# A change to a kernel

A Trainium2 kernel in Tile for eight cores. Each change is traced through the code before it is run; then its result is given, and at the end why.

## The inputs

From the reference program:

~~~python
D_MODEL = 1024
BATCH = 1
SEQ = 1024
DEPTH = 1
CHUNK = 64
Q_BLOCK = 128
DA_HEADS = 8
DA_HEAD_DIM = D_MODEL // (2 * DA_HEADS)
DA_WIDTH = DA_HEADS * 2 * DA_HEAD_DIM
ML_HEADS = 8
ML_WIDTH = D_MODEL
ML_HEAD_DIM = ML_WIDTH // ML_HEADS
CONV_K = 4
N_BUCKETS = 32
MAX_DISTANCE = 128
NORM_EPS = 1e-6
SUBLN_EPS = 1e-5
HEAD_LN_EPS = 1e-5
NEG_INF = -1e30
IN_SIZES = (DA_WIDTH, DA_WIDTH, DA_WIDTH, DA_WIDTH,
            ML_WIDTH, ML_WIDTH, ML_WIDTH, ML_WIDTH, ML_WIDTH,
            ML_HEADS, ML_HEADS, D_MODEL, D_MODEL)
D_IN = 4 * DA_WIDTH + 5 * ML_WIDTH + 2 * ML_HEADS + 2 * D_MODEL
kernel_name = "hybrid_diffattn_mlstm_gated_block"
_drawn_inputs = setup_float32
def setup_float32(seed: int = 0) -> dict:
    key = jax.random.key(0)
    ks = jax.random.split(key, 18)
    b_if = jnp.stack([
        _normal(ks[8], (DEPTH, ML_HEADS), 0.1),
        jnp.linspace(3.0, 6.0, ML_HEADS, dtype=jnp.float32)[None, :] + _normal(ks[9], (DEPTH, ML_HEADS), 0.1),
    ], axis=1)
    return {
        "x": _normal(ks[0], (BATCH, SEQ, D_MODEL), 1.0),
        "norm_w": 1.0 + _normal(ks[1], (DEPTH, D_MODEL), 0.02),
        "w_in": _normal(ks[2], (DEPTH, D_MODEL, D_IN), D_MODEL ** -0.5),
        "lam": _normal(ks[3], (DEPTH, 4, DA_HEAD_DIM), 0.1),
        "subln_w": 1.0 + _normal(ks[4], (DEPTH, 2 * DA_HEAD_DIM), 0.02),
        "rel_bias": _normal(ks[5], (N_BUCKETS, DA_HEADS), 0.1),
        "conv_w": _normal(ks[6], (DEPTH, 2, CONV_K, ML_WIDTH), CONV_K ** -0.5),
        "conv_b": _normal(ks[7], (DEPTH, 2, ML_WIDTH), 0.02),
        "b_if": b_if,
        "mh_w": 1.0 + _normal(ks[10], (DEPTH, ML_WIDTH), 0.02),
        "b_gate": _normal(ks[11], (DEPTH, 2, D_MODEL), 0.02),
        "w_pa": _normal(ks[12], (DEPTH, DA_WIDTH, D_MODEL), DA_WIDTH ** -0.5),
        "w_pm": _normal(ks[13], (DEPTH, ML_WIDTH, D_MODEL), ML_WIDTH ** -0.5),
        "w_out": _normal(ks[14], (DEPTH, D_MODEL, D_MODEL), D_MODEL ** -0.5),
        "norm_final": 1.0 + _normal(ks[15], (D_MODEL,), 0.02),
    }
def setup_float32(seed=0):
    import zlib
    import numpy as np
    out = dict(_drawn_inputs(seed))
    spreads = {}
    factors = {'norm_w': 4.098,
     'lam': 8.0,
     'subln_w': 28.683,
     'rel_bias': 3.353,
     'conv_b': 64.0,
     'mh_w': 37.419,
     'b_gate': 8.0,
     'norm_final': 8.171}
    for name, (base, spread) in spreads.items():
        noise = np.random.default_rng([zlib.crc32(name.encode()), seed]).standard_normal(out[name].shape)
        drawn = base * np.exp(spread * noise) if base else spread * noise
        out[name] = jnp.asarray(drawn.astype(out[name].dtype))
    for name, factor in factors.items():
        out[name] = (out[name] * factor).astype(out[name].dtype)
    return out
def setup_inputs():
    return {k: jnp.asarray(v).astype(jnp.bfloat16) for k, v in setup_float32(0).items()}
~~~

## The kernel

This version passes the check below. Parts that the changes do not touch are left out, as marked.

~~~python
import math
import ml_dtypes
import numpy as np
import concourse.bass as bass
from concourse import mybir
from concourse.kernels.custom_comms.mesh import tile_mesh_allgather_device, tile_mesh_alltoall_device
ALL = ("core_a", "core_b", "hbm")
GROUPS = [list(range(8))]
BF = mybir.dt.bfloat16
F16 = mybir.dt.float16
F32 = mybir.dt.float32
ALU = mybir.AluOpType
# ... lines 13 to 49 left out
def kernel(tc, ins, outs):
# ... lines 51 to 61 left out
    with es:
        cp = es.enter_context(tc.sbuf_pool(name="cp", bufs=1))
        wk = es.enter_context(tc.sbuf_pool(name="wk", bufs=2))
        sm = es.enter_context(tc.sbuf_pool(name="sm", bufs=3))
        dp = es.enter_context(tc.tile_pool(name="dp", bufs=1, space=bass.MemoryType.DRAM))
        pL = es.enter_context(tc.psum_pool(name="pL", bufs=2))
        pP = es.enter_context(tc.psum_pool(name="pP", bufs=2))
        pT = es.enter_context(tc.psum_pool(name="pT", bufs=2))
# ... lines 70 to 77 stand in the diff
        wv = cp.tile([128, 8, 272], BF, name="wv", tag="wv")
        cb = cp.tile([128, 256], BF, name="cb")
        oh_t = cp.tile([32, 384], BF, name="oh_t")
        e16 = cp.tile([128, 128], F16, name="e16")
        cf = cp.tile([128, 512], F32, name="cf")
        ident, J, oh = cb[:, 0:128], cb[:, 128:256], oh_t[:]
        id32, tri32, nmask, pair = cf[:, 0:128], cf[:, 128:256], cf[:, 256:384], cf[:, 384:512]
        ET = mybir.EngineType
        wm = cp.tile([128, 512], BF, name="wm", tag="yos")
# ... lines 87 to 99 left out
        nc.sync.dma_start(out=xb[0][:, 0:1, :], in_=xr[:, 0:1, :])
# ... lines 101 to 104 left out
        nc.sync.dma_start(out=xb[0][:, 1:2, :], in_=xr[:, 1:2, :])
        sv = cp.tile([22, 128], BF, name="sv")
        nc.scalar.dma_start(out=sv[0:8, :], in_=ins["norm_w"][0].rearrange("(k p) -> k p", p=128))
        nc.sync.dma_start(out=xb[0][:, 2:4, :], in_=xr[:, 2:4, :])
# ... lines 109 to 112 left out
        nc.sync.dma_start(out=xs1[:], in_=x[0, bass.ds(512 + pid * 64, 64), :])
        def wload(dst, sec_off):
            nc.sync.dma_start(out=dst, in_=wr[:, :, bass.ds(sec_off + pid * 128, 128)])
        wload(W["daq"][:], 0)
        wload(W["dak"][:], 1024)
        tp = pP.tile([1, 384], F32, tag="proj")
# ... lines 119 to 124 left out
        wload(wv[:, :, 0:128], 2048)
        nc.sync.dma_start(out=td[:], in_=ts[:])
        wload(wv[:, :, 128:256], 6144)
        nc.sync.dma_start(out=wv[:, :, 256:272], in_=wr[:, :, 9216:9232])
# ... lines 129 to 132 left out
        wload(W["daz"][:], 3072)
# ... lines 134 to 138 left out
        wload(W["mlq"][:], 4096)
# ... lines 140 to 144 left out
        wload(W["mlk"][:], 5120)
        wload(W["mlo"][:], 7168)
        W["mlz"] = cp.tile([128, 8, 128], BF, name="w_mlz", tag="w_mlz")
        wload(W["mlz"][:], 8192)
# ... lines 149 to 157 left out
            cs_ = slice(512 * c2, 512 * c2 + 512)
            nc.sync.dma_start(out=nfb[ps_, :], in_=ins["norm_final"][cs_].partition_broadcast(64))
            for h in range(2):
                nc.sync.dma_start(out=xo[ps_, h, :], in_=x[0, bass.ds(h * 512 + pid * 64, 64), cs_])
        svp = pT.tile([128, 22], BF, tag="tr")
        nc.tensor.transpose(svp[:, 0:8], sv[0:8, :], ident[0:8, 0:8])
# ... lines 164 to 170 stand in the diff
        ss = cp.tile([128, 8], F32, name="ss")
        rs = cp.tile([128, 8], F32, name="rs")
        def x_sq(b):
            junk = wk.tile([128, 1024], BF, tag="aT")
            nc.scalar.activation(out=junk[:], in_=xb[0][:, b, :], func=ACT.Square, accum_out=ss[:, b:b + 1])
            nc.gpsimd.tensor_scalar(out=rs[:, b:b + 1], in0=ss[:, b:b + 1], scalar1=1.0 / 1024, scalar2=1e-6, op0=ALU.mult, op1=ALU.add)
            nc.gpsimd.tensor_tensor(out=rs[:, b:b + 1], in0=rs[:, b:b + 1], in1=nh[:, 0:1], op=ALU.pow)
        dgs = cp.tile([128, 5, 128], F16, name="dgs")
        def x_dg(b):
            nc.vector.tensor_scalar(out=dgs[:, b, :], in0=e16[:], scalar1=rs[:, b:b + 1], scalar2=None, op0=ALU.mult)
        def x_tr(b):
            tr = pL.tile([128, 8, 128], F32, tag="L", name="xt%d" % b)
            for k in range(8):
                nc.tensor.matmul(tr[:, k, :], lhsT=xb[0][:, b, k * 128:(k + 1) * 128], rhs=dgs[:, b, :], start=True, stop=True)
            return tr[:]
        def x_out(b, tr):
            nc.vector.tensor_tensor(out=xT[:, :, b * 128:(b + 1) * 128], in0=tr, in1=nwb, op=ALU.mult)
        def x1_sq():
            junk = wk.tile([128, 1024], BF, tag="aT")
            nc.scalar.activation(out=junk[0:64, :], in_=xs1[:], func=ACT.Square, accum_out=ss[0:64, 4:5])
            nc.gpsimd.tensor_scalar(out=rs[0:64, 4:5], in0=ss[0:64, 4:5], scalar1=1.0 / 1024, scalar2=1e-6, op0=ALU.mult, op1=ALU.add)
            nc.gpsimd.tensor_tensor(out=rs[0:64, 4:5], in0=rs[0:64, 4:5], in1=nh[0:64, 0:1], op=ALU.pow)
            nc.vector.tensor_scalar(out=dgs[0:64, 4, 0:64], in0=e16[0:64, 0:64], scalar1=rs[0:64, 4:5], scalar2=None, op0=ALU.mult)
        def x1_tr():
            tr = pT.tile([128, 8, 64], F32, tag="tr", name="xt4")
            for k in range(8):
                nc.tensor.matmul(tr[:, k, :], lhsT=xs1[:, k * 128:(k + 1) * 128], rhs=dgs[0:64, 4, 0:64], start=True, stop=True)
            nc.vector.tensor_tensor(out=x1m[:], in0=tr[:], in1=svt[:].unsqueeze(2).broadcast_to([128, 8, 64]), op=ALU.mult)
        def xcols(k, lo, hi):
            if lo < 512:
                return xT[:, k, lo:hi]
            return x1[:, k, lo - 512:hi - 512]
        PIN = {ET.Pool, ET.DVE, ET.Activation, ET.PE}
        with tc.manual_schedule(engines=PIN):
# ... lines 205 to 221 left out
        def projT(wt, half):
            ps = pP.tile([128, 512], F32, tag="proj")
            for k in range(8):
                nc.tensor.matmul(ps[:], lhsT=wt[:, k, :], rhs=xcols(k, half * 512, half * 512 + 512), start=(k == 0), stop=(k == 7))
            return ps
        HS = [slice(0, 512), slice(512, 1024)]
        qT = cp.tile([128, 1024], F16, name="qT")
        kT = cp.tile([128, 1024], F16, name="kT")
        vda = cp.tile([128, 8, 128], BF, name="vda")
        vml = cp.tile([128, 8, 129], BF, name="vml")
        nc.gpsimd.memset(vml[:, :, 128:129], 1.0)
        ifr = cp.tile([128, 8, 16], F32, name="ifr")
        def proj_qk(hf):
            pq = pP.tile([128, 512], F32, tag="proj", name="pq%d" % hf)
            pk = pP.tile([128, 512], F32, tag="proj", name="pk%d" % hf)
            pcs = (slice(0, 128), slice(128, 256), slice(256, 512)) if hf == 0 else (slice(0, 512),)
            for cs in pcs:
                xs = slice(512 * hf + cs.start, 512 * hf + cs.stop)
                for n, ps in (("daq", pq), ("dak", pk)):
                    for k in range(8):
                        nc.tensor.matmul(ps[:, cs], lhsT=W[n][:, k, :], rhs=xcols(k, xs.start, xs.stop), start=(k == 0), stop=(k == 7))
            nc.scalar.mul(qT[:, HS[hf]], pq[:], 0.125)
            nc.vector.tensor_copy(out=kT[:, HS[hf]], in_=pk[:])
        def proj_q(hf):
            pq = projT(W["daq"], hf)
            nc.scalar.mul(qT[:, HS[hf]], pq[:], 0.125)
        def proj_k(hf):
            pk = projT(W["dak"], hf)
            nc.vector.tensor_copy(out=kT[:, HS[hf]], in_=pk[:])
        def proj_v(hf, lo=0, hi=4):
            for b in range(4 * hf + lo, 4 * hf + hi):
                ps = pP.tile([128, 272], F32, tag="proj")
# ... lines 254 to 261 stand in the diff
            if ps is None:
                ps = projT(W[wname], hf)
            th = wk.tile([128, 512], F32, tag="th")
            nc.scalar.activation(out=th[:], in_=ps[:], func=ACT.Tanh, scale=0.5)
            nc.vector.scalar_tensor_tensor(out=sz[:, HS[hf]], in0=th[:], scalar=1.0, in1=ps[:], op0=ALU.add, op1=ALU.mult)
        with tc.manual_schedule(engines=PIN):
# ... lines 268 to 272 left out
            nc.vector.tensor_reduce(out=ls[:], in_=lp[:], axis=AX.X, op=ALU.add)
# ... lines 274 to 279 left out
        sw_ = cp.tile([128, 22], F32, name="sw_")
        nc.vector.tensor_copy(out=sw_[:], in_=svq[:])
        subw = cp.tile([128, 1], F32, name="subw")
        nc.gpsimd.tensor_scalar(out=subw[:], in0=sw_[:, 8:9], scalar1=0.4, scalar2=0.0, op0=ALU.mult, op1=ALU.add)
        mhw = cp.tile([128, 1], F32, name="mhw")
        nc.gpsimd.tensor_scalar(out=mhw[:], in0=sw_[:, 9:10], scalar1=0.25, scalar2=0.0, op0=ALU.mult, op1=ALU.add)
        hcb = cp.tile([128, 2], F32, name="hcb")
        nc.gpsimd.tensor_scalar(out=hcb[:], in0=sw_[:, 20:22], scalar1=0.5, scalar2=0.0, op0=ALU.mult, op1=ALU.add)
        hbg = cp.tile([128, 2], F32, name="hbg")
        nc.gpsimd.tensor_scalar(out=hbg[:], in0=sw_[:, 10:12], scalar1=0.5, scalar2=0.0, op0=ALU.mult, op1=ALU.add)
        yaT = cp.tile([128, 8, 128], BF, name="yaT")
        ssA = cp.tile([128, 8], F32, name="ssA")
        la = cp.tile([128, 8], F32, name="la")
        yos = {}
        def da_block(i):
# ... lines 295 to 301 left out
            for c0 in range(0, nk, 512):
                cw = min(512, nk - c0)
                for p in range(2):
                    pr = slice(64 * p, 64 * p + 64)
                    nc.tensor.matmul(Ls[p][:, c0:c0 + cw], lhsT=qT[pr, i * 128:(i + 1) * 128], rhs=kT[pr, c0:c0 + cw], start=True, stop=False, skip_group_check=True)
# ... lines 307 to 313 left out
            for p in range(2):
                if i >= 4:
                    nc.vector.tensor_reduce(out=nm[:, p:p + 1], in_=Ls[p][:, 0:nk], axis=AX.X, op=ALU.max, negate=True)
                pt = wk.tile([128, 1024], BF, tag="P%d" % p)
                l1 = sm.tile([128, 1], F32, tag="l1")
                lt = la[:, i:i + 1] if p == 0 else l1[:]
                nc.scalar.activation(out=pt[:, 0:nk], in_=Ls[p][:, 0:nk], func=ACT.Exp, bias=nm[:, p:p + 1], accum_out=lt)
                P.append(pt)
                l.append(lt)
            yield
# ... lines 324 to 326 left out
            at = wk.tile([128, 1024], BF, tag="attn")
            nc.vector.scalar_tensor_tensor(out=at[:, 0:nk], in0=P[1][:, 0:nk], scalar=cc[:, 0:1], in1=P[0][:, 0:nk], op0=ALU.mult, op1=ALU.add)
            yield
# ... lines 330 to 332 left out
            aT = wk.tile([128, 8, 128], BF, tag="aT")
            nc.scalar.copy(out=aT[:, 0:i + 1, :], in_=tr[:, 0:i + 1, :])
            yield
            yo = pT.tile([128, 128], F32, tag="tr")
            for kb in range(i + 1):
                nc.tensor.matmul(yo[:], lhsT=aT[:, kb, :], rhs=vda[:, kb, :], start=(kb == 0), stop=(kb == i))
# ... lines 339 to 345 stand in the diff
            el = sm.tile([128, 4], F32, tag="el")
            nc.vector.scalar_tensor_tensor(out=el[:, 0:nb], in0=la[:, bsl], scalar=1.28e-3, in1=la[:, bsl], op0=ALU.mult, op1=ALU.mult)
            nc.vector.tensor_tensor(out=el[:, 0:nb], in0=el[:, 0:nb], in1=ssA[:, bsl], op=ALU.add)
            nc.vector.tensor_scalar(out=el[:, 0:nb], in0=el[:, 0:nb], scalar1=1.0 / 128, scalar2=None, op0=ALU.mult)
            nc.gpsimd.tensor_tensor(out=el[:, 0:nb], in0=el[:, 0:nb], in1=nh[:, 0:nb], op=ALU.pow)
            yield
            yt = pT.tile([128, 4, 128], BF, tag="tr")
            for j in range(nb):
                yn = wk.tile([128, 128], BF, tag="yn")
                nc.scalar.activation(out=yn[:], in_=yos[b0 // 4][:, j0 + j, :], func=ACT.Copy, scale=el[:, j:j + 1])
                nc.tensor.transpose(yt[:, j, :], yn[:], ident)
            nc.vector.scalar_tensor_tensor(out=yaT[:, bsl, :], in0=yt[:, 0:nb, :], scalar=subw[:, 0:1], in1=szA[:, b0 * 128:(b0 + nb) * 128].rearrange("p (b t) -> p b t", t=128), op0=ALU.mult, op1=ALU.mult)
        def exchange(src, w, dt, nm):
            dst = cp.tile([128, 8, w], dt, name=nm)
            tile_mesh_alltoall_device(tc, dst[:], src, replica_groups=GROUPS, stream=nm)
            return dst
        yaR, ymR, gR = {}, {}, {}
        G = {}
        def ml_gates():
            ifb = cp.tile([128, 8, 16], F32, name="ifb")
            nc.gpsimd.tensor_tensor(out=ifb[:], in0=ifr[:], in1=bif[:].unsqueeze(1).broadcast_to([128, 8, 16]), op=ALU.add)
            nc.gpsimd.tensor_tensor(out=ifb[:], in0=ifb[:], in1=selt[:].unsqueeze(1).broadcast_to([128, 8, 16]), op=ALU.mult)
            g2 = cp.tile([128, 8, 2], F32, name="g2")
            nc.vector.tensor_reduce(out=g2[:], in_=ifb[:].rearrange("p b (g h) -> p b g h", g=2), axis=AX.X, op=ALU.add)
            ig, fg = g2[:, :, 0], g2[:, :, 1]
            ab = cp.tile([128, 8], F32, name="ab")
# ... lines 372 to 377 stand in the diff
            zz = cp.tile([128, 8], F32, name="zz")
            nc.gpsimd.memset(zz[:], 0.0)
            nc.gpsimd.memset(lfx[:, 0:1], 0.0)
            nc.vector.tensor_tensor_scan(out=lfx[:, 1:8], data0=lf[:, 0:7], data1=zz[:, 0:7], initial=0.0, op0=ALU.add, op1=ALU.add)
            ones32 = cp.tile([128, 128], F32, name="ones32")
            nc.gpsimd.memset(ones32[:], 1.0)
            Bp = pT.tile([128, 8], F32, tag="tr")
            nc.tensor.matmul(Bp[:], lhsT=tri32, rhs=lf[:], start=True, stop=False)
            nc.tensor.matmul(Bp[:], lhsT=ones32[:], rhs=lfx[:], start=False, stop=True)
            Bs = cp.tile([128, 8], F32, name="Bs")
            nc.vector.tensor_copy(out=Bs[:], in_=Bp[:])
            a_ = cp.tile([128, 8], F32, name="a_")
            nc.vector.tensor_tensor(out=a_[:], in0=ig, in1=Bs[:], op=ALU.subtract)
            ah = cp.tile([128, 3, 8], BF, name="ah")
            ar = cp.tile([128, 2, 8], F32, name="ar")
            nc.vector.tensor_copy(out=ah[:, 0, :], in_=a_[:])
            nc.vector.tensor_tensor(out=ar[:, 0, :], in0=a_[:], in1=ah[:, 0, :], op=ALU.subtract)
            nc.vector.tensor_copy(out=ah[:, 1, :], in_=ar[:, 0, :])
            nc.vector.tensor_tensor(out=ar[:, 1, :], in0=ar[:, 0, :], in1=ah[:, 1, :], op=ALU.subtract)
            nc.vector.tensor_copy(out=ah[:, 2, :], in_=ar[:, 1, :])
            G.update(Bs=Bs, a_=a_, ah=ah)
        def ml_gates2():
            Bs, a_, ah = G["Bs"], G["a_"], G["ah"]
            zb = cp.tile([128, 512], BF, name="zb")
            nc.gpsimd.memset(zb[:], 0.0)
            Mbc = cp.tile([128, 1024], F32, name="Mbc")
            for hf in range(2):
                ap_ = pL.tile([128, 4, 128], F32, tag="L", name="ap%d" % hf)
                for b in range(4):
# ... lines 407 to 412 stand in the diff
                nc.tensor.transpose(Mcp[:, b:b + 1], Mr[:, b * 128:(b + 1) * 128], id32[0:1, 0:1])
            emt = cp.tile([128, 8], F32, name="emt")
            nc.vector.tensor_tensor(out=emt[:], in0=Mcp[:], in1=Bs[:], op=ALU.add)
            nc.scalar.activation(out=emt[:], in_=emt[:], func=ACT.Exp, scale=-1.0)
            Mb3 = Mbc[:].rearrange("p (b t) -> p b t", t=128)
            ac = cp.tile([128, 8], F32, name="ac")
            nc.gpsimd.tensor_scalar(out=ac[:], in0=a_[:], scalar1=1.0, scalar2=math.log(0.25 * 128 ** -0.5), op0=ALU.mult, op1=ALU.add)
            wsx = cp.tile([128, 8], F32, name="wsx")
            nc.gpsimd.tensor_tensor(out=wsx[:], in0=ac[:], in1=Mb3[:, :, 127], op=ALU.subtract)
            nc.scalar.activation(out=wsx[:], in_=wsx[:], func=ACT.Exp)
            dec = cp.tile([128, 8], F32, name="dec")
            nc.gpsimd.tensor_tensor(out=dec[:, 1:8], in0=Mb3[:, 0:7, 127], in1=Mb3[:, 1:8, 127], op=ALU.subtract)
            nc.scalar.activation(out=dec[:, 1:8], in_=dec[:, 1:8], func=ACT.Exp)
            Mm = cp.tile([128, 8, 128], F32, name="Mm", tag="Mm")
            for hf in range(2):
                nc.gpsimd.tensor_tensor(out=Mm[:, 4 * hf:4 * hf + 4, :], in0=Mb3[:, 4 * hf:4 * hf + 4, :], in1=nmask.unsqueeze(1).broadcast_to([128, 4, 128]), op=ALU.add)
            G.update(emt=emt, Mb3=Mb3, ac=ac, wsx=wsx, dec=dec, Mm=Mm)
        raws = {n: cp.tile([128, 1027], F16, name="raw" + n) for n in ("mlq", "mlk")}
        sil = {n: cp.tile([128, 1024], BF, name="sil" + n) for n in ("mlq", "mlk")}
        for n in raws:
            nc.gpsimd.memset(raws[n][:, 0:3], 0.0)
        cbr = cp.tile([1, 256], BF, name="cbr")
        for j in range(2):
            nc.sync.dma_start(out=cbr[:, j * 128:(j + 1) * 128], in_=ins["conv_b"][0, j:j + 1, :])
        ones1 = cp.tile([1, 512], BF, name="ones1")
        nc.gpsimd.memset(ones1[:], 1.0)
# ... lines 439 to 479 stand in the diff
        kw = cp.tile([128, 8, 128], BF, name="kw")
        qe = cp.tile([128, 8, 128], BF, name="qe")
        we = cp.tile([128, 8, 128], BF, name="we")
        sw = we
        oz = szM
        Cs = cp.tile([128, 129], F32, name="Cs")
        ymT = cp.tile([128, 8, 128], BF, name="ymT")
        carry = {}
        def ml_front(hf):
            mq, mk = sil["mlq"], sil["mlk"]
            bl = list(range(4 * hf, 4 * hf + 4))
            bsl = slice(4 * hf, 4 * hf + 4)
            Mb3 = G["Mb3"]
            for b in bl:
# ... lines 494 to 499 stand in the diff
            nc.vector.tensor_tensor(out=kw[:, bsl, :], in0=tr[:], in1=G["wsx"][:, bsl].unsqueeze(2).broadcast_to([128, 4, 128]), op=ALU.mult)
            sp = pT.tile([128, 4, 128], F32, tag="tr")
            for j, b in enumerate(bl):
                bs = slice(b * 128, (b + 1) * 128)
                nc.tensor.matmul(sp[:, j, :], lhsT=mk[:, bs], rhs=mq[:, bs], start=True, stop=True)
            nc.vector.tensor_tensor(out=sw[:, bsl, :], in0=sp[:], in1=we[:, bsl, :], op=ALU.mult)
            lo = max(1, 4 * hf)
# ... lines 507 to 519 stand in the diff
            for j in range(4):
                b = 4 * hf + j
                pr_, tg = (pT, "tr") if hf == 0 else (pL, "L")
                hp = pr_.tile([128, 129], F32, tag=tg, name="hp%d" % b)
                nc.tensor.matmul(hp[:], lhsT=sw[:, b, :], rhs=vml[:, b, :], start=True, stop=(b == 0))
                if b > 0:
                    nc.tensor.matmul(hp[:], lhsT=qe[:, b, :], rhs=carry["C"][:], start=False, stop=True)
                if b < 7:
                    up = pr_.tile([128, 129], F32, tag=tg, name="up%d" % b)
                    nc.tensor.matmul(up[:], lhsT=kw[:, b, :], rhs=vml[:, b, :], start=True, stop=True)
                    if b == 0:
                        nc.vector.tensor_copy(out=Cs[:], in_=up[:])
                    else:
                        nc.vector.scalar_tensor_tensor(out=Cs[:], in0=Cs[:], scalar=G["dec"][:, b:b + 1], in1=up[:], op0=ALU.mult, op1=ALU.add)
                    Cb = wk.tile([128, 129], BF, tag="Cb")
                    nc.vector.tensor_copy(out=Cb[:], in_=Cs[:])
                    carry["C"] = Cb
                nc.scalar.copy(out=hs[:, j, :], in_=hp[:])
                nc.vector.bn_stats(out=bst[:, j, :], in_=hs[:, j, 0:128])
                nc.vector.bn_aggr(out=mv[:, j, :], in_=bst[:, j, :])
                yield
            d2 = cp.tile([128, 4], F32, name="d2%d" % hf)
            nc.scalar.activation(out=d2[:], in_=hs[:, :, 128], func=ACT.Abs)
            nc.vector.tensor_tensor(out=d2[:], in0=d2[:], in1=G["emt"][:, bsl], op=ALU.max)
            nc.vector.tensor_scalar(out=d2[:], in0=d2[:], scalar1=1e18, scalar2=1e-5 ** 0.5, op0=ALU.min, op1=ALU.mult)
            nc.vector.tensor_tensor(out=d2[:], in0=d2[:], in1=d2[:], op=ALU.mult)
            nc.vector.tensor_tensor(out=d2[:], in0=d2[:], in1=mv[:, :, 1], op=ALU.add)
            nc.gpsimd.tensor_tensor(out=d2[:], in0=d2[:], in1=nh[:, 0:4], op=ALU.pow)
            nmr = cp.tile([128, 4], F32, name="nmr%d" % hf)
            nc.vector.scalar_tensor_tensor(out=nmr[:], in0=mv[:, :, 0], scalar=-1.0, in1=d2[:], op0=ALU.mult, op1=ALU.mult)
            yield
            yt = pr_.tile([128, 4, 128], BF, tag=tg, name="ymt%d" % hf)
            for j in range(4):
                hn = wk.tile([128, 128], BF, tag="yn")
                nc.scalar.activation(out=hn[:], in_=hs[:, j, 0:128], func=ACT.Identity, scale=d2[:, j:j + 1], bias=nmr[:, j:j + 1])
                nc.tensor.transpose(yt[:, j, :], hn[:], ident)
            nc.vector.scalar_tensor_tensor(out=ymT[:, bsl, :], in0=yt[:], scalar=mhw[:, 0:1], in1=oz[:, HS[hf]].rearrange("p (b t) -> p b t", t=128), op0=ALU.mult, op1=ALU.mult)
        def send_y(hf):
            bsl = slice(4 * hf, 4 * hf + 4)
            v = lambda t: t[:, bsl, :].rearrange("p b t -> p (b t)").rearrange("p (s r) -> p s r", r=64)
            return v
        def load_gates():
            for n, o, off in (("ga", "daq", 9232), ("gm", "dak", 10256)):
# ... lines 563 to 569 stand in the diff
                    nc.tensor.matmul(ps[:], lhsT=W[n][:, k, :], rhs=xcols(k, 512 * hf, 512 * hf + 512), start=(k == 0), stop=(k == 7))
                    if k % 2 == 1 and k < 7:
                        yield
                nc.scalar.activation(out=gT[:, :, g * 64:(g + 1) * 64], in_=ps[:].rearrange("p (s r) -> p s r", r=64), func=ACT.Tanh, scale=0.5, bias=hbg[:, g:g + 1])
                if g == 0:
                    yield
            gR[hf] = exchange(gT[:], 128, F16, "gR%d" % hf)
            yield
        TM, MT = {}, {}
        def out_first(hf, g):
            wt, yR = ((wpa, yaR), (wpm, ymR))[g]
            t = wk.tile([128, 8, 64], F32, tag="accmlk")
            TM[hf] = t
            for q in range(2):
                qs = slice(4 * q, 4 * q + 4)
                pp = pP.tile([128, 4, 64], F32, tag="proj", name="pf%d%d" % (hf, q))
                for c in range(4 * q, 4 * q + 4):
                    for k in range(8):
                        nc.tensor.matmul(pp[:, c - 4 * q, :], lhsT=wt[:, k, c * 128:(c + 1) * 128], rhs=yR[hf][:, k, :], start=(k == 0), stop=(k == 7))
                    if c % 4 < 3:
                        yield
                nc.vector.scalar_tensor_tensor(out=t[:, qs, :], in0=gR[hf][:, qs, g * 64:(g + 1) * 64], scalar=1.0, in1=pp[:], op0=ALU.add, op1=ALU.mult)
                yield
        def out_second(hf, g):
            wt, yR = ((wpa, yaR), (wpm, ymR))[g]
            tm = TM[hf]
            ta = wk.tile([128, 8, 64], F32, tag="accmlq")
            mT = wk.tile([128, 8, 64], BF, tag="P0")
            for q in range(2):
                qs = slice(4 * q, 4 * q + 4)
                pp = pL.tile([128, 4, 64], F32, tag="L", name="pa%d%d" % (hf, q))
                for c in range(4 * q, 4 * q + 4):
                    for k in range(8):
                        nc.tensor.matmul(pp[:, c - 4 * q, :], lhsT=wt[:, k, c * 128:(c + 1) * 128], rhs=yR[hf][:, k, :], start=(k == 0), stop=(k == 7))
                    if c % 4 < 3:
                        yield
                nc.vector.scalar_tensor_tensor(out=ta[:, qs, :], in0=gR[hf][:, qs, g * 64:(g + 1) * 64], scalar=1.0, in1=pp[:], op0=ALU.add, op1=ALU.mult)
                nc.vector.tensor_tensor(out=mT[:, qs, :], in0=ta[:, qs, :], in1=tm[:, qs, :], op=ALU.add)
                MT[hf] = mT
                yield
        def out_stage(hf):
            mT = MT[hf]
            po = pP.tile([128, 512], F32, tag="proj", name="po%d" % hf)
            for k in range(8):
                for c2 in range(2):
                    nc.tensor.matmul(po[64 * c2:64 * c2 + 64, :], lhsT=mT[:, k, :], rhs=wo[:, k, HS[c2]], start=(k == 0), stop=(k == 7))
            hres = wk.tile([128, 512], F32, tag="tmq")
            fs = sm.tile([128, 2], F32, tag="fs")
            jf = wk.tile([128, 512], BF, tag="aT")
            QS = [slice(0, 256), slice(256, 512)]
            for q in range(2):
                nc.vector.scalar_tensor_tensor(out=hres[:, QS[q]], in0=po[:, QS[q]], scalar=0.5, in1=xo[:, hf, QS[q]], op0=ALU.mult, op1=ALU.add)
                nc.scalar.activation(out=jf[:, QS[q]], in_=hres[:, QS[q]], func=ACT.Square, accum_out=fs[:, q:q + 1])
            yield
            fp = pT.tile([128, 1], F32, tag="tr")
            for q in range(2):
                nc.tensor.matmul(fp[:], lhsT=pair, rhs=fs[:, q:q + 1], start=(q == 0), stop=(q == 1))
            f2 = sm.tile([128, 1], F32, tag="f2")
            nc.vector.tensor_scalar(out=f2[:], in0=fp[:], scalar1=1.0 / 1024, scalar2=1e-6, op0=ALU.mult, op1=ALU.add)
            nc.gpsimd.tensor_tensor(out=f2[:], in0=f2[:], in1=nh[:, 0:1], op=ALU.pow)
            orow = out[0, HS[hf], :].rearrange("(R r) c -> r R c", r=64)
# ... lines 631 to 637 stand in the diff
                    (nc.sync if hf == 0 or c2 == 0 else nc.scalar).dma_start(out=orow[:, :, co:co + 256], in_=oall[64 * c2:64 * c2 + 64, :, :])
# ... lines 639 to 645 stand in the diff
        with tc.manual_schedule(engines=PIN):
            step(0)
            proj_v(0, 0, 1)
            step(1)
            proj_v(0, 1, 2)
            step(0)
            proj_v(0, 2, 3)
            step(0, 1, 2)
            proj_v(0, 3, 4)
            step(1, 2, 0)
            pz = projT(W["daz"], 0)
            step(2, 1)
            thz = wk.tile([128, 512], F32, tag="th")
            nc.scalar.activation(out=thz[:], in_=pz[:], func=ACT.Tanh, scale=0.5)
            step(3)
            nc.vector.scalar_tensor_tensor(out=szA[:, HS[0]], in0=thz[:], scalar=1.0, in1=pz[:], op0=ALU.add, op1=ALU.mult)
            proj_q(1)
# ... lines 663 to 696 stand in the diff
        o0, m1 = out_stage(0), out_first(1, 1)
        next(o0)
        with tc.manual_schedule(engines={ET.PE, ET.DVE}):
            for _ in range(5):
                next(m1)
            run(o0)
            run(m1)
            run(out_second(1, 0))
            run(out_stage(1))
~~~

## The check

Each version is built for the chip and then run in the instruction-level simulator with its race detector on. The run must end, and the outputs must be finite and agree with the reference within bounds. A version can fail by a data race, a semaphore race, a deadlock, NaN or inf, wrong values, a read of memory that it has not written, or a refusal by the build. The simulator fills memory that was never written with NaN and refuses most reads of bytes that still belong to an earlier tile. Tile gives a tile its slot at its first write; tiles of one tag take their slots in the order in which the code first writes them, while other ready work may be reordered; a deadlock over slots is found when the kernel is built.

## Change 1, to the kernel above

~~~diff
--- before.py
+++ after.py
@@ -70,8 +70,8 @@
         es.enter_context(tc.manual_schedule(engines={mybir.EngineType.SP}))
         xr = x[0].rearrange("(b p) d -> p b d", p=128)
         wr = w_in[0].rearrange("(k p) c -> p k c", p=128)
-        xb = [cp.tile([128, 4, 1024], BF, name="xb0")]
-        xs1 = cp.tile([64, 1024], BF, name="xs1")
+        xb = [cp.tile([128, 4, 1024], BF, name="xb0", tag="xb0")]
+        xs1 = cp.tile([64, 1024], BF, name="xs1", tag="xs1")
         W = {}
         for n in ("daq", "dak", "mlq", "mlk", "daz", "mlo"):
             W[n] = cp.tile([128, 8, 128], BF, name="w_" + n, tag="w_" + n)
@@ -164,7 +164,7 @@
         svt = cp.tile([128, 8], F32, name="svt")
         nc.vector.tensor_copy(out=svt[:], in_=svp[:, 0:8])
         nwb = svt[:].unsqueeze(2).broadcast_to([128, 8, 128])
-        xT = cp.tile([128, 8, 512], F16, name="xT")
+        xT = cp.tile([128, 8, 512], F16, name="xT", tag="xT")
         x1m = cp.tile([128, 8, 64], F16, name="x1m")
         x1 = cp.tile([128, 8, 512], F16, name="x1")
         x1v = x1[:].rearrange("p k (R r) -> p k R r", r=64)
@@ -254,8 +254,9 @@
                 for k in range(8):
                     nc.tensor.matmul(ps[:], lhsT=xcols(k, b * 128, b * 128 + 128), rhs=wv[:, k, :], start=(k == 0), stop=(k == 7))
                 nc.vector.tensor_copy(out=ifr[:, b, :], in_=ps[:, 256:272])
-                nc.scalar.copy(out=vda[:, b, :], in_=ps[:, 0:128])
-                nc.scalar.copy(out=vml[:, b, 0:128], in_=ps[:, 128:256])
+                cpy = nc.scalar.copy if hf == 0 else nc.vector.tensor_copy
+                cpy(out=vda[:, b, :], in_=ps[:, 0:128])
+                cpy(out=vml[:, b, 0:128], in_=ps[:, 128:256])
         szA = cp.tile([128, 1024], BF, name="szA")
         szM = cp.tile([128, 1024], BF, name="szM")
         def silu_part(sz, wname, hf, ps=None):
@@ -339,7 +340,7 @@
             jk = wk.tile([128, 128], BF, tag="jk")
             nc.scalar.activation(out=jk[:], in_=yo[:], func=ACT.Square, accum_out=ssA[:, i:i + 1])
             if i % 4 == 0:
-                yos[i // 4] = cp.tile([128, 4, 128], F32, name="yos%d" % (i // 4), tag="yos")
+                yos[i // 4] = cp.tile([128, 4, 128], F32, name="yos%d" % (i // 4), tag=("yos", "yos1")[i // 4])
             nc.scalar.copy(out=yos[i // 4][:, i % 4, :], in_=yo[:])
         def da_norm(b0, nb):
             bsl, j0 = slice(b0, b0 + nb), b0 % 4
@@ -372,6 +373,7 @@
             nc.scalar.activation(out=ab[:], in_=fg, func=ACT.Abs)
             nc.scalar.activation(out=ab[:], in_=ab[:], func=ACT.Exp, scale=-1.0)
             nc.scalar.activation(out=ab[:], in_=ab[:], func=ACT.Ln, bias=1.0)
+            yield
             lf = cp.tile([128, 8], F32, name="lf")
             nc.vector.scalar_tensor_tensor(out=lf[:], in0=fg, scalar=0.0, in1=ab[:], op0=ALU.min, op1=ALU.subtract)
             lfx = cp.tile([128, 8], F32, name="lfx")
@@ -407,6 +409,7 @@
                     for j in range(3):
                         nc.tensor.matmul(ap_[:, b, :], lhsT=ah[:, j, 4 * hf + b:4 * hf + b + 1].broadcast_to([128, 128]), rhs=ident, start=(j == 0), stop=(j == 2))
                 nc.vector.tensor_tensor_scan(out=Mbc[:, HS[hf]], data0=ap_[:].rearrange("p b t -> p (b t)"), data1=zb[:], initial=(0.0 if hf == 0 else Mbc[:, 511:512]), op0=ALU.max, op1=ALU.max)
+            yield
             Mr = Mbc[0:1, :]
             Mcp = pT.tile([128, 8], F32, tag="tr")
             for b in range(8):
@@ -439,41 +442,16 @@
         cdg = cp.tile([128, 8, 128], F16, name="cdg")
         for j in range(8):
             nc.gpsimd.tensor_scalar(out=cdg[:, j, :], in0=e16[:], scalar1=sw_[:, 12 + j:13 + j], scalar2=0.0, op0=ALU.mult, op1=ALU.add)
-        def conv_silu(n, base, hf, eng):
+        def conv_silu(n, hf):
             raw = raws[n]
+            t = 0 if n == "mlq" else 1
             ps = projT(W[n], hf)
             (nc.vector.tensor_copy if hf == 0 else nc.scalar.copy)(out=raw[:, 3 + hf * 512:3 + hf * 512 + 512], in_=ps[:])
-            t = 0 if n == "mlq" else 1
-            rw = [raw[:, j + hf * 512:j + hf * 512 + 512] for j in range(4)]
-            tap = [sw_[:, base + j:base + j + 1] for j in range(4)]
-            cbias = sw_[:, 20 + t:21 + t]
-            if eng == "pe":
-                acc = pP.tile([128, 512], F32, tag="proj")
-                if hf == 1:
-                    nc.tensor.matmul(acc[:], lhsT=cbr[:, t * 128:(t + 1) * 128], rhs=ones1[:], start=True, stop=False)
-                for j in range(4):
-                    nc.tensor.matmul(acc[:], lhsT=cdg[:, 4 * t + j, :], rhs=rw[j], start=(hf == 0 and j == 0), stop=(j == 3))
-                th = wk.tile([128, 512], F32, tag="th")
-                if hf == 1:
-                    nc.scalar.activation(out=th[:], in_=acc[:], func=ACT.Tanh, scale=0.5)
-                    nc.vector.scalar_tensor_tensor(out=sil[n][:, HS[hf]], in0=th[:], scalar=1.0, in1=acc[:], op0=ALU.add, op1=ALU.mult)
-                    return
-                nc.scalar.activation(out=th[:], in_=acc[:], func=ACT.Tanh, scale=0.5, bias=hcb[:, t:t + 1])
-                nc.gpsimd.tensor_scalar(out=th[:], in0=th[:], scalar1=1.0, scalar2=1.0, op0=ALU.mult, op1=ALU.add)
-                nc.vector.scalar_tensor_tensor(out=sil[n][:, HS[hf]], in0=acc[:], scalar=cbias, in1=th[:], op0=ALU.add, op1=ALU.mult)
-                return
-            elif eng == "dve":
-                acc = wk.tile([128, 512], F32, tag="accmlq")
-                nc.vector.tensor_scalar(out=acc[:], in0=rw[3], scalar1=tap[3], scalar2=cbias, op0=ALU.mult, op1=ALU.add)
-                for j in range(3):
-                    nc.vector.scalar_tensor_tensor(out=acc[:], in0=rw[j], scalar=tap[j], in1=acc[:], op0=ALU.mult, op1=ALU.add)
-            else:
-                acc = wk.tile([128, 512], F32, tag="accmlk")
-                nc.gpsimd.tensor_scalar(out=acc[:], in0=rw[3], scalar1=tap[3], scalar2=cbias, op0=ALU.mult, op1=ALU.add)
-                for j in range(3):
-                    tt = wk.tile([128, 512], F32, tag="tmq")
-                    nc.gpsimd.tensor_scalar(out=tt[:], in0=rw[j], scalar1=tap[j], scalar2=0.0, op0=ALU.mult, op1=ALU.add)
-                    nc.gpsimd.tensor_tensor(out=acc[:], in0=acc[:], in1=tt[:], op=ALU.add)
+            yield
+            acc = pP.tile([128, 512], F32, tag="proj")
+            nc.tensor.matmul(acc[:], lhsT=cbr[:, t * 128:(t + 1) * 128], rhs=ones1[:], start=True, stop=False)
+            for j in range(4):
+                nc.tensor.matmul(acc[:], lhsT=cdg[:, 4 * t + j, :], rhs=raw[:, j + hf * 512:j + hf * 512 + 512], start=False, stop=(j == 3))
             th = wk.tile([128, 512], F32, tag="th")
             nc.scalar.activation(out=th[:], in_=acc[:], func=ACT.Tanh, scale=0.5)
             nc.vector.scalar_tensor_tensor(out=sil[n][:, HS[hf]], in0=th[:], scalar=1.0, in1=acc[:], op0=ALU.add, op1=ALU.mult)
@@ -494,6 +472,7 @@
                 if b:
                     nc.scalar.activation(out=qe[:, b, :], in_=Mb3[:, b, :], func=ACT.Exp, scale=-1.0, bias=Mb3[:, b - 1, 127:128])
                 nc.scalar.activation(out=we[:, b, :], in_=G["Mm"][:, b, :], func=ACT.Exp, scale=-1.0, bias=G["ac"][:, b:b + 1])
+            yield
             tr = pT.tile([128, 4, 128], BF, tag="tr")
             for j, b in enumerate(bl):
                 nc.tensor.transpose(tr[:, j, :], mk[:, b * 128:(b + 1) * 128], ident)
@@ -507,13 +486,14 @@
             nc.vector.tensor_tensor(out=qe[:, lo:4 * hf + 4, :], in0=qe[:, lo:4 * hf + 4, :], in1=mq[:, lo * 128:(4 * hf + 4) * 128].rearrange("p (b t) -> p b t", t=128), op=ALU.mult)
         def ml_oz(hf):
             ps = projT(W["mlo"], hf)
-            th = wk.tile([128, 512], F32, tag="th")
+            th = wk.tile([128, 512], F32, tag="tmq")
             nc.scalar.activation(out=th[:], in_=ps[:], func=ACT.Tanh, scale=0.5)
+            yield
             silu_part(szM, "mlz", hf)
             nc.gpsimd.tensor_scalar(out=th[:], in0=th[:], scalar1=1.0, scalar2=1.0, op0=ALU.mult, op1=ALU.add)
             nc.gpsimd.tensor_tensor(out=oz[:, HS[hf]], in0=th[:], in1=szM[:, HS[hf]], op=ALU.mult)
         def ml_chunks(hf):
-            hs = cp.tile([128, 4, 129], F32, name="hs%d" % hf, tag="hs")
+            hs = cp.tile([128, 4, 129], F32, name="hs%d" % hf, tag="hs%d" % hf)
             bst = cp.tile([128, 4, 6], F32, name="bst%d" % hf)
             mv = cp.tile([128, 4, 2], F32, name="mv%d" % hf)
             bsl = slice(4 * hf, 4 * hf + 4)
@@ -563,7 +543,7 @@
                 W[n] = cp.tile([128, 8, 128], BF, name="w_" + n, tag="w_" + o)
                 wload(W[n][:], off)
         def gates(hf):
-            gT = cp.tile([128, 8, 128], F16, name="gT%d" % hf, tag="gT")
+            gT = cp.tile([128, 8, 128], F16, name="gT%d" % hf, tag=("xs1", "w_mlo")[hf])
             for g, n in ((0, "ga"), (1, "gm")):
                 ps = pP.tile([128, 512], F32, tag="proj")
                 for k in range(8):
@@ -631,7 +611,7 @@
             for q in range(2):
                 ob = wk.tile([128, 256], BF, tag="attn")
                 nc.vector.scalar_tensor_tensor(out=ob[:], in0=hres[:, QS[q]], scalar=f2[:, 0:1], in1=nfb[:, QS[q]], op0=ALU.mult, op1=ALU.mult)
-                oall = cp.tile([128, 8, 256], BF, name="oall%d%d" % (hf, q), tag=("xb0", "xb1", "wv", "Mm")[2 * hf + q])
+                oall = cp.tile([128, 8, 256], BF, name="oall%d%d" % (hf, q), tag=("xb0", "xT", "wv", "Mm")[2 * hf + q])
                 tile_mesh_allgather_device(tc, oall[:], ob[:], "R p f -> S p R f", replica_groups=GROUPS, stream="o%d%d" % (hf, q))
                 for c2 in range(2):
                     co = 512 * c2 + 256 * q
@@ -639,7 +619,7 @@
         def run(g):
             for _ in g:
                 pass
-        d = [da_block(i) for i in range(4)]
+        d = [da_block(i) for i in range(8)]
         def step(*bs):
             for b in bs:
                 next(d[b], None)
@@ -663,34 +643,88 @@
             step(2, 3)
             proj_k(1)
             step(3)
+            step(4)
             proj_v(1, 0, 1)
             step(3)
-            proj_v(1, 1, 4)
-        run(da_block(4))
-        conv_silu("mlk", 16, 0, "pe")
-        conv_silu("mlq", 12, 0, "pe")
-        ml_gates()
-        run(da_norm(0, 4))
+            proj_v(1, 1, 3)
+            step(4)
+            proj_v(1, 3, 4)
+            step(4)
+            gA, gB = ml_gates(), ml_gates2()
+            next(gA)
+            ck, cq = conv_silu("mlk", 0), conv_silu("mlq", 0)
+            next(ck)
+            step(4)
+            next(cq)
+            run(gA)
+            step(5)
+            run(ck)
+            n0 = da_norm(0, 4)
+            next(n0)
+            run(cq)
+            oz0 = ml_oz(0)
+            next(oz0)
+            step(5)
+            run(n0)
         yaR[0] = exchange(send_y(0)(yaT), 64, BF, "yaR0")
-        ml_gates2()
-        run(da_block(5))
-        ml_front(0)
-        ml_oz(0)
-        run(ml_chunks(0))
+        load_gates()
+        with tc.manual_schedule(engines=PIN):
+            run(oz0)
+            next(gB)
+            step(5)
+            ck, cq = conv_silu("mlk", 1), conv_silu("mlq", 1)
+            next(ck)
+            step(5)
+            run(gB)
+            step(6)
+            f0 = ml_front(0)
+            next(f0)
+            next(cq)
+            run(f0)
+            step(6)
+            c0 = ml_chunks(0)
+            next(c0)
+            run(ck)
+            next(c0)
+            step(6)
+            run(cq)
+            next(c0)
+            step(6)
+            pz = projT(W["daz"], 1)
+            next(c0)
+            step(7)
+            silu_part(szA, None, 1, pz)
+            next(c0)
+            oz1 = ml_oz(1)
+            next(oz1)
+            run(c0)
         ymR[0] = exchange(send_y(0)(ymT), 64, BF, "ymR0")
-        load_gates()
-        conv_silu("mlk", 16, 1, "pe")
-        conv_silu("mlq", 12, 1, "pe")
-        run(da_block(6))
-        ml_front(1)
-        silu_part(szA, "daz", 1)
-        run(da_block(7))
-        ml_oz(1)
-        run(ml_chunks(1))
+        with tc.manual_schedule(engines=PIN):
+            step(7)
+            f1 = ml_front(1)
+            next(f1)
+            run(oz1)
+            run(f1)
+            step(7)
+            g0 = gates(0)
+            c1 = ml_chunks(1)
+            next(c1)
+            next(g0)
+            next(c1)
+            step(7)
+            next(g0)
+            next(c1)
+            next(g0)
+            next(c1)
+            n1 = da_norm(4, 4)
+            next(n1)
+            next(g0)
+            next(c1)
+            run(n1)
+        yaR[1] = exchange(send_y(1)(yaT), 64, BF, "yaR1")
+        run(c1)
         ymR[1] = exchange(send_y(1)(ymT), 64, BF, "ymR1")
-        run(da_norm(4, 4))
-        yaR[1] = exchange(send_y(1)(yaT), 64, BF, "yaR1")
-        run(gates(0))
+        run(g0)
         run(gates(1))
         run(out_first(0, 0))
         run(out_second(0, 1))
~~~

### Trace

1. The diff, hunk by hunk.
   - `xb0`, `xs1` and `xT` get explicit tags.
   - `proj_v` evacuates half 1 on VectorE.
   - `yos` is split into tags `yos` and `yos1`.
   - `ml_gates`, `ml_gates2`, `ml_front`, `ml_oz` and `conv_silu` gain one yield each.
   - `conv_silu` keeps only the TensorE path, now with the bias matmul in both halves.
   - `ml_oz` moves its `th` to tag `tmq`. `hs` gets one tag per half.
   - `gT` takes tags `xs1` and `w_mlo`. `oall01` takes `xT` instead of `xb1`.
   - `d` grows to 8 blocks, and the driver interleaves the generators in pinned regions.

2. Do the `next` calls ever run past a generator's end?
   - `da_block` prints three yields, so four segments; the old calls for block 0 also number four. Block 4 is stepped after `proj_k(1)`, then after `proj_v(1, 1, 3)`, after `proj_v(1, 3, 4)` and after `next(ck)`: four. Blocks 5, 6 and 7 also get four each, and `step` has a `None` default.
   - `c0` is called with `next` five times. The generator has four loop yields plus one after `nmr`, which is five, so `run(c0)` executes the tail. `c1` also gets five.
   - `g0` gets four: three at k = 1, 3, 5 and one after the first tanh.
   - `gA`, `gB`, `n0`, `n1`, `f0`, `f1`, `oz0`, `oz1` and each conv get one `next` against one yield. No StopIteration arises.

3. Are values produced before they are read?
   - Block 4's first segment reads `qT` and `kT` columns from 512, written by `proj_q(1)` and `proj_k(1)`. Its last segment reads `vda[:, 0:5]`, written by then.
   - `next(gA)` leads to reads of all of `ifr`, whose block 7 comes from `proj_v(1, 3, 4)` just before.
   - `next(gB)` reads `G["Bs"]`, and `run(gA)` has already reached `G.update(Bs=Bs, ...)`.
   - `next(f0)` reads `Mb3`, `Mm` and `ac`, filled by `run(gB)`.
   - `run(f0)` reads `sil` half 0, filled by the first `run(ck)` and `run(cq)`.
   - `c0` reads `sw[:, 0, :]` and `dec` after those. Its tail reads `oz` half 0, finished by `run(oz0)`.
   - `run(f1)` needs `sil` half 1: the second `run(ck)` and `run(cq)` precede it.
   - `run(n1)` needs `szA` half 1, written by `silu_part(szA, None, 1, pz)`, and `yos[1]`, complete after the fourth `step(7)`. That step stands before `next(n1)`, so each read has its writer.

4. The convolution. For hf = 0 the taps read raw columns 0 to 514: 0 to 2 from the memset, 3 to 514 from the VectorE copy. For hf = 1 they read 512 to 1026, where 512 to 514 come from half 0 and the rest from the new copy. The PSUM group opens with the `cbr` matmul `start=True` over all 512 columns, then four with `start=False`, the last with `stop`. The Trainium skill's PSUM page says a first matmul clears the bits of its bank and overwrites, and later ones add; that matches. The result (1 + tanh(a/2))·a with a including bias equals the old half-0 form, where `hcb` is half the bias. `cbr` and `ones1` are filled before the driver starts. The values stay the same.

5. Can a slot cycle form under the pinned order? A cycle needs a tile with an access coded after its slot was handed on.
   - `proj` (2 slots): `pz` stays open over `next(c0)` and `step(7)`, neither of which takes `proj`. `g0` holds one `proj` tile over `c1`, `step(7)` and `next(n1)`; `c1` uses `L`, the others `tr` or none.
   - `tr` (2): a `c0` chunk holds `hp` and `up` together and both are read in that segment. In `ml_front` `tr` is read before `sp` is written. `yt` and `Mcp` close in their own segment.
   - `L` (2): block segment 1 takes at most two, and the exps read them before its yield. The two `ap_` tiles are scanned before the yield in `gB`. `c1` starts after block 7's exps.
   - `P0`, `P1`, `attn` (2 each): at most two blocks are open (3 and 4).
   - `Cb` (2): C of chunk b−1 is read by chunk b's `hp` before the next `Cb`; the carry from chunk 3 is read by chunk 4 in `c1`.
   - `tmq` (2): one `th` from `ml_oz` stays open, and `hres` comes only later. Separate `th` use by convs between `next(oz0)` and `run(oz0)` does not touch it; the tag move is what prevents that hold.
   - `yn`, `el`, `jk`: short-lived, one generator at a time.
   
   The lines behind `nm`, `cc` and the block's `tr` tile are left out; the order of segments already ran in the passing code for blocks 0 to 3.

6. Single-slot tags in `cp`.
   - `yos1`: block 4's last segment writes before `run(n0)` reads `yos[0]`. With the old shared tag that would block; `tag=("yos", "yos1")[i // 4]` closes it.
   - `xs1`: 2048 bytes on 64 partitions against `gT0` 8·128·2 = 2048 on 128; the bytes are reserved on all partitions. Its last reader is `x1_tr`, well before `gates(0)`.
   - `w_mlo`: 2048 against 2048. The last reader is `projT(W["mlo"], 1)` in `next(oz1)`, before `gates(1)`.
   - `xT`: 8192 bytes, `oall01` needs 4096. The last readers are the `gates(0)` matmuls; `out_stage(0)` follows in code.
   - `Mm`: read last in `next(f1)`, before `oall11`.
   - `load_gates` refills `w_daq` and `w_dak`: the last readers are `proj_q(1)` and `proj_k(1)`, both earlier, so the SP queue's wait is met by work already issued.

7. Might peers write `oall01` into the `xT` bytes too early? The gather's internals are not printed. The tile's write is tracked like those into `wv` and `Mm`, and the tile takes its slot only after `xT` is released; nothing printed singles out `xT`.

8. Space and operands. `yos1` adds 2048 bytes and the second `hs` 2064; tags `gT` (2048) and `xb1` (4096) vanish. Growth is negative. The VectorE copies for half 1 read PSUM and write bf16 SBUF; the skill allows both. The silu product has one PSUM input, `acc`, beside SBUF `th`.

9. Exchanges. `yaR1` now precedes `ymR1`, and the gates exchange follows both, with a stream name each and the same order on every core. `yaR0` waits on `run(n0)`, already coded, so no core sends after waiting on something only its later code supplies.

10. Weighing. The riskiest new access is the write of `yos1` ahead of the norm of the first half, closed by its own tag; next is `gT` over `xs1` and `w_mlo`, closed by the earlier last readers. No fault was found in the printed lines. What is left is the unseen code inside `da_block` and the collectives. The forecast is a pass.

Verdict before the run: it passes the check (chance of passing: 83 in 100).

### Result

The version passed the check.

## Why change 1 passed

A near version deadlocked:

~~~text
concourse.bass_interp.DeadlockException: Deadlock detected!
Tile yos1_739 (needed by I-740, InstTensorCopy from kernel.py::344) is waiting for a slot of tag 'yos' of pool 'cp' (bufs=1); all of that tag's slots are held by yos0_544.
Tile ps_816 (needed by I-817, InstMatmult from kernel.py::225) is waiting for a slot of tag 'proj' of pool 'pP' (bufs=2); all of that tag's slots are held by acc_793, acc_807.
If the tiles on a line above must be live at the same time, raise bufs= for their tag or give some of them another tag.
Core 0, ins I-788, InstActivation from kernel.py::321 deadlocked waiting for instruction I-740, InstTensorCopy from kernel.py::344 to start in instruction I-788
[cut]
~~~

From that version to this one (the hunks that bear on the fault; 5 others are left out):

~~~diff
--- before.py
+++ after.py
@@ -341,5 +341,5 @@
             nc.scalar.activation(out=jk[:], in_=yo[:], func=ACT.Square, accum_out=ssA[:, i:i + 1])
             if i % 4 == 0:
-                yos[i // 4] = cp.tile([128, 4, 128], F32, name="yos%d" % (i // 4), tag="yos")
+                yos[i // 4] = cp.tile([128, 4, 128], F32, name="yos%d" % (i // 4), tag=("yos", "yos1")[i // 4])
             nc.scalar.copy(out=yos[i // 4][:, i % 4, :], in_=yo[:])
         def da_norm(b0, nb):
~~~

The change codes block 4's last segment ahead of the second half of `da_norm(0, 4)`. That segment runs `nc.scalar.copy(out=yos[i // 4][:, i % 4, :], in_=yo[:])` and so first writes `yos[1]`. `run(n0)` comes later and holds the last readers of `yos[0]`, the activations with `in_=yos[b0 // 4][:, j0 + j, :]`. Both sit on ScalarE, inside `tc.manual_schedule(engines=PIN)`, so code order is kept.

With one tag and `bufs=1`, the copy needs a slot that only ScalarE work coded behind it can free. `tag=("yos", "yos1")[i // 4]` gives each half its own slot.

The near version kept `tag="yos"`, and its message says so: `yos1_739`, needed by I-740, waits for the slot held by `yos0_544`. The other entries are likely consequences: `acc_793` and `acc_807` hold `proj` because their tanh reads stand behind the stuck copy, and I-788 waits for I-740.

The deciding rule, one live tile per slot of a tag, comes from the message. The kernel before the change shared the tag safely: `run(da_block(4))` also preceded `run(da_norm(0, 4))`, but outside the pinned block, so the norm's ready ScalarE work could likely be moved ahead.

On a chip. No chip run of this version is shown, and a pass in the simulator leaves that open.

The trace in hindsight. Step 6 decided it: "With the old shared tag that would block", which the near run confirms.

Two false statements, neither decisive. Step 5, "at most two blocks are open (3 and 4)": `step(0, 1, 2)` leaves blocks 0, 1 and 2 open; two holds from block 3 on. Step 5 again, "Separate `th` use by convs between `next(oz0)` and `run(oz0)`": no conv runs there, and `th` has two slots, enough for `ml_oz` and `silu_part`, so the `tmq` move closes no cycle.

Recounted and right: four segments per block, five `next` calls on `c0` and `c1`, four on `g0`, and the sizes 2048, 2064, 4096 and 8192.

Steps 2 and 5 lean on left-out parts of `da_block`, step 7 on the unprinted gather; the pass settles those doubts for the simulator.

To carry over. When a driver is reordered under a pinned schedule, take each tag with `bufs=1` and check that the last reader of the old tile is coded before the first write of the next one; if both are on one pinned engine in the other order inside one pinned block, give the tiles separate slots or code the reader first.
